# A change to a kernel

A Trainium2 kernel in raw Bass. Each change is traced through the code before it is run; then its result is given, and at the end why.

## The inputs

From the reference program:

~~~python
D_MODEL = 1024
BATCH = 1
SEQ = 256
DEPTH = 2
CTX_LEN = 256
GRID_W = 64
EPS = 1e-6
ROPE_BASE = 10000.0
Q_BLOCK = 128
MLA_HEADS = 8
MLA_Q_RANK = 384
MLA_KV_RANK = 256
MLA_NOPE = 64
MLA_ROPE = 32
MLA_V = 64
MLA_SCALE = (MLA_NOPE + MLA_ROPE) ** -0.5
GLA_HEADS = 4
GLA_DK = 64
GLA_DV = 128
GLA_GATE_RANK = 16
GLA_GATE_TAU = 16.0
GLA_CHUNK = 64
GLA_QK_W = GLA_HEADS * GLA_DK
GLA_V_W = GLA_HEADS * GLA_DV
NA_HEADS = 8
NA_HEAD_DIM = 64
NA_KH = 8
NA_KW = 16
NA_W = NA_HEADS * NA_HEAD_DIM
NA_SCALE = NA_HEAD_DIM ** -0.5
FFN_HIDDEN = ((8 * D_MODEL + 3 * 256 - 1) // (3 * 256)) * 256
N_BRANCH = 3
MLA_OUT_W = MLA_HEADS * MLA_V
A_SPLITS = (MLA_Q_RANK, MLA_KV_RANK, MLA_ROPE)
B_SPLITS = (GLA_QK_W, GLA_QK_W, GLA_V_W, GLA_V_W, GLA_GATE_RANK, GLA_GATE_RANK)
C_SPLITS = (NA_W, NA_W, NA_W)
GROUP_SPLITS = (sum(A_SPLITS), sum(B_SPLITS), sum(C_SPLITS), N_BRANCH * D_MODEL)
IN_WIDTH = sum(GROUP_SPLITS)
_first_inputs = first_inputs
HEAD_DIM = 64
WINDOW = 128
def setup_inputs(seed=0):
    out = dict(first_inputs(seed))
    for name, value in second_inputs(seed + 1).items():
        if name != "x":
            out[name + "_2"] = value
    return out
def setup_inputs(seed=0):
    import zlib
    import numpy as np
    out = dict(_drawn_inputs(seed))
    spreads = {}
    factors = {'diff_subln_g_2': 8.0, 'swa_sink_2': 8.0}
    for name, (base, spread) in spreads.items():
        noise = np.random.default_rng([zlib.crc32(name.encode()), seed]).standard_normal(out[name].shape)
        drawn = base * np.exp(spread * noise) if base else spread * noise
        out[name] = __import__('jax').numpy.asarray(drawn.astype(out[name].dtype))
    for name, factor in factors.items():
        out[name] = (out[name] * factor).astype(out[name].dtype)
    return out
~~~

## The kernel

This version passes the check below. Parts that the changes do not touch are left out, as marked.

~~~python
import math
from contextlib import ExitStack, contextmanager
import numpy as np
import concourse.bass as bass
from concourse import mybir
F32, F32R, BF16, I32 = mybir.dt.float32, mybir.dt.float32r, mybir.dt.bfloat16, mybir.dt.int32
ALU, ACT, AX = mybir.AluOpType, mybir.ActivationFunctionType, mybir.AxisListType
P = 128
D, KD = 1024, 8
S, T = 256, 512
L = 2
QR, KVR, NOPE, ROPE, HD = 384, 256, 64, 32, 64
# ... lines 13 to 82 left out
    def tick(self, label=None, by=1):
        self.count += by
        if label is not None:
            self.marks[label] = (self.count, 0, 1)
        return self.sem, by
    def mark(self, label):
        self.marks[label] = (self.count, 0, 1)
    def at(self, label, turn=None):
        if self.known is None:
            return self.sem, 1
        base, per, n = self.known[label]
        if turn is None:
            return self.sem, base + per * (n - 1)
        return self.sem, turn * per + base if per else base
def program(nc, a, out, known):
    signals = {}
    with ExitStack() as stack:
# ... lines 100 to 116 left out
        pe_done, act_done = signal("pe_done"), signal("act_done")
        dve_done, pool_done = signal("dve_done"), signal("pool_done")
# ... lines 119 to 131 left out
        def at(offset, name, shape, dt=F32):
            n = int(np.prod(shape[1:])) * (2 if dt == BF16 else 4)
            t = nc.alloc_sbuf_tensor_at(name, shape, dt, offset=offset)
            return t, offset + ((n + 31) // 32) * 32
# ... lines 136 to 148 left out
        eps = sb("eps", [P, 3])
# ... lines 150 to 159 left out
        modt, _ = at(y_at, "modt", [P, 48 * P])
        gates, _ = at(y_at - 3 * T * 4, "gates", [P, 3, T])
# ... lines 162 to 166 left out
        psum = stack.enter_context(nc.psum_tensor("psum", [P, 8, 512], F32))
        bank = [psum[:, b, :] for b in range(8)]
# ... lines 169 to 184 left out
        ytok, _ = at(y_at + 4 * T * 4, "ytok", [P, 4, 512])
        downs, _ = at(o_att, "downs", [P, 5, T])
        rt, _ = at(y_at + 8 * T * 4, "rt", [P, S])
        st8, _ = at(y_at + 9 * T * 4, "st8", [P, 16])
# ... lines 189 to 194 left out
        ktok, _ = at(y_at + 8 * T * 4, "ktok", [P, 4, S])
# ... lines 196 to 198 left out
        expc, _ = at(y_at + 10 * T * 4, "expc", [P, 2, T])
        o_t = o
        lr, _ = at(o_t, "lr", [P, T])
        gtmp, o = at(o_t + 2048, "gtmp", [P, 512])
        attm, o = at(o, "attm", [P, 512])
        state, _ = at(y_at - 2 * T * 4, "state", [P, 2, 2, S])
# ... lines 205 to 209 left out
        nk, o = at(o, "nk", [P, 4, T])
# ... lines 211 to 213 left out
        nst, o = at(o, "nst", [P, 16])
# ... lines 215 to 221 left out
        yl, _ = at(y_at, "yl", [P, 12, T], F32R)
        h_n, _ = at(scratch, "h_n", [P, 3, T])
# ... lines 224 to 231 left out
        subln, o = at(o, "subln", [P, L, P])
# ... lines 233 to 240 left out
        apt, o = at(o, "apt", [P, 2, S])
        ast, o = at(o, "ast", [P, 24])
        ytok2, _ = at(y_at + 14 * S * 4, "ytok2", [P, 2, D])
        ed, o = at(o, "ed", [P, 2, T])
        top = max(top, o)
        f2, _ = at(y_at, "f2", [P, 14, S])
# ... lines 247 to 252 stand in the diff
            name, l_ = tag
            return 24 * l_ + 8 * ("ffn1", "out2", "ffn2").index(name)
# ... lines 255 to 284 left out
        def line(*panels):
            first = len(sizes)
            segments.append((1, first, list(panels)))
            sizes.extend(s for s, _ in panels)
            return first
        def loop(turns, *panels):
            first = len(sizes)
            segments.append((turns, first, list(panels)))
            sizes.extend(s for _ in range(turns) for s, _ in panels)
# ... lines 294 to 343 left out
        def split_act(act, p0, per=0, it=0, turns=1):
# ... lines 345 to 351 left out
            act.activation(whi[slot][:, 0:size], raw[slot][:, 0:size], ACT.Copy).then_inc(hi_ready, 1)
# ... lines 353 to 390 left out
        def act_squares(act, tag, srcs, cols, eps_i, n_feat, bk, ready):
# ... lines 392 to 397 left out
            act.activation(stat[:, cols], bank[bk][:, cols], ACT.Sqrt, bias=eps[:, eps_i:eps_i + 1],
                           scale=1.0 / n_feat).then_inc(*act_done.tick((tag, "std")))
        def dve_rstd(dve, tag, cols):
            dve.wait_ge(*act_done.at((tag, "std")))
            dve.reciprocal(stat[:, cols], stat[:, cols]).then_inc(*dve_done.tick((tag, "rstd")))
            dve.wait_ge(*dve_done.at((tag, "rstd")))
# ... lines 404 to 412 left out
        def _(pe):
# ... lines 414 to 453 left out
            def generic_t(l_tag, p, toks, g0, banks=(4, 5, 6, 7)):
# ... lines 455 to 463 left out
                    else:
                        m.then_inc(*pe_done.tick((l_tag, "mm", g)))
# ... lines 466 to 496 stand in the diff
                for i, t in enumerate(toks):
                    for b in range(n_tiles // 4):
# ... lines 499 to 505 left out
            def ffn(tag, p0, t0, cols, last=False, fresh=None):
                if fresh is not None:
                    pe.wait_ge(*dve_done.at((fresh, "rstd")))
# ... lines 509 to 548 left out
            for l in range(L):
# ... lines 550 to 616 left out
                raw_items = mla_items(l)
# ... lines 618 to 632 left out
                items = [dict(nk=nk, dv=64, scores=mla_scores(hd, q, k0, nk), p=lambda j: pr[:, j % 2, :],
                              pt=lambda j: prt[:, j % 2, :],
# ... lines 635 to 753 left out
                na_list = sorted(raw_items, key=lambda x: (x[1], x[0]))
                items = [dict(nk=n_, dv=64, scores=na_scores(hd, q, k0, n_), p=lambda j: npr[:, j % 2, :],
                              pt=lambda j: nprt[:, j % 2, :],
# ... lines 757 to 823 left out
            for l in range(L):
                for which in (1, 2):
                    if which == 2:
# ... lines 827 to 864 left out
                        def diff_scores(hd, q):
                            def run(b, b2):
                                for c in range(2):
                                    m = pe.matmul((b, b2)[c][:, 0:S], f2[64 * c:64 * c + 64, hd, P * q:P * q + P],
# ... lines 869 to 876 left out
                        items = [dict(nk=S, dv=P, diff=True, scores=diff_scores(hd, q), p=lambda j: ap_[:, j % 2, :],
                                      pt=lambda j: apt[:, j % 2, :], v=[dvt[:, c, P * hd:P * hd + P] for c in range(2)])
                                 for hd in range(4) for q in range(2)]
                        items += [dict(nk=S, dv=64, scores=swa_scores(hd, q), p=lambda j: ap_[:, j % 2, :],
                                       pt=lambda j: apt[:, j % 2, :],
                                       v=[dvt[:, c, 512 + 64 * (hd // 4):576 + 64 * (hd // 4)] for c in range(2)])
                                  for hd in range(8) for q in range(2)]
                        attend(tg, items, lambda n: None)
# ... lines 885 to 887 left out
                        stage(pe, "pe", tg, ("att2", l))
# ... lines 889 to 916 left out
        def _(act):
# ... lines 918 to 923 left out
            for v in range(2):
                m = act.activation(ch[:, :, v], sq[:, 0, 8 * v:8 * v + 8], ACT.Copy)
# ... lines 926 to 929 left out
            def norm_hi(tag, nk, src, dst, parts, rdy):
                for k in range(nk):
                    act.wait_ge(*dve_done.at((tag, "t", k)))
                    for cols, bias in parts(k):
                        if bias is None:
                            m = act.activation(dst(k, cols), src(k, cols), ACT.Copy)
                        else:
                            m = act.activation(dst(k, cols), src(k, cols), ACT.Identity, bias=bias)
# ... lines 938 to 944 stand in the diff
                        act.wait_ge(*dve_done.at((tag, "max", n)))
                        if it_.get("diff"):
# ... lines 947 to 969 stand in the diff
                    step(p, per, it, turns)
                    act.wait_ge(panel_used, it * per + (p + 1))
# ... lines 972 to 975 left out
                    act.activation(hidh[:, s_, c, :], hidf[:, c, :], ACT.Copy).then_inc(hid_hi, 1)
# ... lines 977 to 990 left out
            for l in range(L):
# ... lines 992 to 1012 left out
                for name, n_, c_, off, bk, dst in (("q", 3, slice(0, TM), 0, 6, qdh), ("kv", 2, slice(0, T), 3, 5, kvh)):
                    t2 = (tg, name)
                    act.wait_ge(*dve_done.at((tg, "ev", 5)))
                    for k in range(n_):
# ... lines 1017 to 1019 left out
                    act.wait_ge(*pe_done.at((t2, "sum", n_ - 1)))
                    act.activation(stat[:, c_], bank[bk][:, c_], ACT.Sqrt, bias=eps[:, 0:1],
                                   scale=1.0 / (P * n_)).then_inc(*act_done.tick((t2, "std")))
                    for k in range(n_):
                        act.wait_ge(*dve_done.at((t2, "t", k)))
                        act.activation(dst[:, k, c_], downs[:, off + k, c_], ACT.Copy).then_inc(*act_done.tick((t2, "hi", k)))
                raw_items = mla_items(l)
                per = len(raw_items) // HEADS
                def q_evac(hd):
# ... lines 1029 to 1032 left out
                    act.activation(qt[0:QH, hd % 2, 0:TM], bank[6][0:QH, 0:TM], ACT.Copy, scale=MLA_SCALE
# ... lines 1034 to 1036 left out
                def hook(n):
                    if n % per == 1 and n // per + 1 < HEADS:
                        q_evac(n // per + 1)
# ... lines 1040 to 1046 stand in the diff
                tg = ("gla", l)
                p0 = base["gla", l]
                stage(act, "act", tg, ("mla", l))
                for j in range(5):
                    step(p0 + j)
                for t in range(4):
                    act.wait_ge(*dve_done.at((tg, "negabs", t)))
                    act.activation(expc[:, 0, :], gtmp[:], ACT.Exp).then_inc(*act_done.tick((tg, "zexp", t)))
                    act.wait_ge(*act_done.at((tg, "zexp", t)))
                    act.activation(expc[:, 1, :], expc[:, 0, :], ACT.Ln, bias=1.0).then_inc(*act_done.tick((tg, "ln", t)))
                    act.wait_ge(*dve_done.at((tg, "la", t)))
                for d, dn in enumerate("fb"):
# ... lines 1059 to 1062 left out
                    for f in range(2):
                        act.wait_ge(*pe_done.at((dt_, "cum", f)))
                        act.activation(expc[:, f, :], bank[4 + f], ACT.Exp).then_inc(*act_done.tick((dt_, "expp", f)))
                        act.activation(kinv[:, f, :], bank[4 + f], ACT.Exp, scale=-1.0).then_inc(*act_done.tick((dt_, "expn", f)))
                    for t in range(4):
                        act.wait_ge(*pe_done.at((dt_, "rem", t)))
                        act.activation(kend[:, t, :], bank[6 + t % 2][:, 0:S], ACT.Exp).then_inc(*act_done.tick((dt_, "rem", t)))
# ... lines 1070 to 1077 left out
                for i in range(OT):
                    if i:
                        act.wait_ge(*act_done.at((tg, "ss", i - 1, 3)))
                    for hd in range(4):
                        act.activation(expc[:, 0, P * hd:P * hd + P], bank[i][:, P * hd:P * hd + P], ACT.Square,
                                       accum_out=gst[:, 4 * i + hd:4 * i + hd + 1]).then_inc(*act_done.tick((tg, "ss", i, hd)))
                act.wait_ge(*act_done.at((tg, "ss", OT - 1, 3)))
                act.activation(gst[:, 0:4 * OT], gst[:, 0:4 * OT], ACT.Sqrt, bias=eps[:, 0:1], scale=1.0 / P
# ... lines 1086 to 1094 left out
                na_list = sorted(raw_items, key=lambda x: (x[1], x[0]))
                def turned(i):
                    act.wait_ge(*pe_done.at((tg, "turn", i)))
                    act.activation(y[:, 8:12, P * i:P * i + P], bank[6].rearrange("p (c n) -> p c n", c=4), ACT.Copy
                                   ).then_inc(*act_done.tick((tg, "turned", i)))
                def na_hook(n):
# ... lines 1101 to 1107 stand in the diff
                tg = ("merge", l)
                p0 = base["merge", l]
                stage(act, "act", tg, ("na", l))
                for k in range(12):
                    m = act.activation(yh[:, k, 0:TM], y[:, k, 0:TM], ACT.Copy)
# ... lines 1113 to 1130 left out
                for k in range(8):
                    act.activation(xh[:, k, 0:TM], mf[:, k, 0:TM], ACT.Copy).then_inc(*act_done.tick((tg, "mh", k)))
# ... lines 1133 to 1153 left out
            act.activation(ast[:, 0:2 * L], ast[:, 0:2 * L], ACT.Exp).then_inc(*act_done.tick("lam exp"))
            act_squares(act, "final", [h[:, k, 0:S] for k in range(8)], slice(0, S), 0, D, 6, lambda k: None)
            for k in range(8):
                act.wait_ge(*dve_done.at(("final", "t", k)))
                act.activation(xh[:, k, 0:S], h[:, k, 0:S], ACT.Copy).then_inc(*act_done.tick(("final", "hi", k)))
            end("act", "block2")
            prev = "block2"
            def layer_norm_act(tg):
                act.wait_ge(*pe_done.at((tg, "mean", 7)))
                act.activation(rtmp[:, 0, :], bank[ln_bank(tg)][:, 0:S], ACT.Copy, scale=1.0 / D
# ... lines 1164 to 1166 left out
                for k in range(8):
                    act.wait_ge(*dve_done.at((tg, "t", k)))
                    act.activation(xh[:, k, 0:S], h[:, k, 0:S], ACT.Identity, bias=col("ln_b_2", ln_col(tg) + k)
                                   ).then_inc(*act_done.tick((tg, "hi", k)))
            for l in range(L):
                for which in (1, 2):
                    if which == 2:
# ... lines 1174 to 1176 left out
                            step(base[tg] + j)
                        end("act", tg)
# ... lines 1179 to 1189 stand in the diff
                        for i in range(2):
                            for hd in range(4):
# ... lines 1192 to 1200 stand in the diff
                                g = 2 * i + b
                                act.wait_ge(*pe_done.at(((tg, "y"), "turn", g)))
                                act.activation(xh[:, 4 * b:4 * b + 4, P * i:P * i + P], bank[6 + g % 2].rearrange("p (c n) -> p c n", c=4),
                                               ACT.Copy).then_inc(*act_done.tick((tg, "turned hi", g)))
                        end("act", tg)
                        tg = ("out2", l)
                        stage(act, "act", tg, ("att2", l))
# ... lines 1208 to 1223 left out
        def _(dve):
# ... lines 1225 to 1243 left out
            def modulated_norm(tg, l, tile0, cols_n):
                w = "norm1_w" if tile0 == 0 else "norm2_w"
                for v in range(2):
                    m = dve.scalar_tensor_tensor(mul[:, v, :], mod[:, 2 * l + v, tile0 + 8:tile0 + 16], 1.0,
                                                 par[:, PAR[w][0] + 8 * l:PAR[w][0] + 8 * l + 8], ALU.add, ALU.mult)
# ... lines 1249 to 1251 left out
                for k in range(9):
                    if k < 8:
                        if k >= 3:
                            dve.wait_ge(*dve_done.at((tg, "lo", k - 3)))
                        for kind, c in KINDS[:cols_n // S]:
                            m = dve.scalar_tensor_tensor(h_n[:, k % 3, c], h[:, k, c], mul[:, kind, k:k + 1], stat[:, c],
                                                         ALU.mult, ALU.mult)
                        m.then_inc(*dve_done.tick((tg, "t", k)))
                    if k:
                        j = k - 1
                        dve.wait_ge(*act_done.at((tg, "hi", j)))
                        for kind, c in KINDS[:cols_n // S]:
# ... lines 1264 to 1286 stand in the diff
                            dve.wait_ge(*dve_done.at((tag, "m0", n)))
                            dve.tensor_scalar(it_["st"](n, 0), it_["st"](n, 0), it_["sink"], -1.0, ALU.max, ALU.mult
                                              ).then_inc(*dve_done.tick((tag, "max", n)))
                        else:
                            dve.tensor_reduce(it_["st"](n, 0), b[:, 0:it_["nk"]], AX.X, ALU.max, negate=True
                                              ).then_inc(*dve_done.tick((tag, "max", n)))
                    if 1 <= n <= N and items[n - 1].get("diff"):
                        j = n - 1
                        it_ = items[j]
                        dve.wait_ge(*act_done.at((tag, "exp", j)))
                        dve.reciprocal(it_["st2"](j, 2), it_["st2"](j, 2)).then_inc(*dve_done.tick((tag, "r", j)))
# ... lines 1298 to 1300 left out
                        dve.tensor_tensor(it_["st"](j, 3), it_["st"](j, 3), it_["neglam"], ALU.mult)
                        dve.tensor_scalar(it_["p"](j), it_["e"](j)[:, 0:S], it_["st"](j, 2), None, ALU.mult
                                          ).then_inc(*dve_done.tick((tag, "a0", j)))
# ... lines 1304 to 1316 stand in the diff
                            dve.wait_ge(*act_done.at((tag, "sink", j)))
                            dve.tensor_tensor(it_["st"](j, 2), it_["st"](j, 2), it_["st"](j, 3), ALU.add
                                              ).then_inc(*dve_done.tick((tag, "den", j)))
                            dve.wait_ge(*dve_done.at((tag, "den", j)))
# ... lines 1321 to 1327 stand in the diff
                    step(p, per, it, turns)
                    dve.wait_ge(silu_done, it * nstep + (t + 1))
                    if t >= 2:
                        dve.wait_ge(hid_hi, it * nstep + (t - 1))
                    dve.tensor_tensor(hidf[:, c, :], sg[:, c, :], bank[4 + c][:, S:2 * S], ALU.mult).then_inc(hid_done, 1)
# ... lines 1333 to 1354 left out
            for l in range(L):
# ... lines 1356 to 1403 left out
                def rope(dst, rot, label):
                    dve.tensor_tensor(rt[R, :], rot, sin1, ALU.mult)
                    dve.tensor_tensor(dst, dst, cos1, ALU.mult).then_inc(*dve_done.tick((label, "c")))
# ... lines 1407 to 1410 left out
                for name, n_, c_, off, hi_, lo_, w in (("q", 3, slice(0, TM), 0, qdh, qdl, "mla_q_norm_w"),
# ... lines 1412 to 1414 left out
                    for k in range(n_):
                        dve.scalar_tensor_tensor(downs[:, off + k, c_], downs[:, off + k, c_], col(w, n_ * l + k), stat[:, c_],
                                                 ALU.mult, ALU.mult).then_inc(*dve_done.tick((t2, "t", k)))
                    for k in range(n_):
# ... lines 1419 to 1425 left out
                raw_items = mla_items(l)
                per = len(raw_items) // HEADS
# ... lines 1428 to 1437 left out
                def hook(n):
                    if n % per == 1 and n // per + 1 < HEADS:
                        heads(n // per + 1)
# ... lines 1441 to 1447 stand in the diff
                    dve_done.mark(((tg, "y"), "ready", i))
                turn_evac((tg, "y"), range(OT), lambda i, b, src: dve.tensor_copy(y[:, 0:4, P * i:P * i + P], src))
# ... lines 1450 to 1454 left out
                for j in range(5):
                    step(p0 + j)
                    n = (2, 2, 4, 4, 1)[j]
                    for i in range(n):
                        product(dve, tg, p0 + j, i, n, g)
                        b = bank[4 + g % 4]
                        if j == 0:
                            m = dve.tensor_scalar(gq[:, i, :], b, 64 ** -0.5, None, ALU.mult)
# ... lines 1463 to 1470 left out
                for t in range(4):
# ... lines 1472 to 1475 left out
                    dve.scalar_tensor_tensor(gtmp[:], la[:, t, :], 2.0, zb, ALU.mult, ALU.subtract).then_inc(*dve_done.tick((tg, "negabs", t)))
# ... lines 1477 to 1480 left out
                for d, dn in enumerate("fb"):
# ... lines 1482 to 1486 left out
                    for f in range(2):
                        dve.wait_ge(*act_done.at((dt_, "expp", f)))
                        dve.tensor_tensor(qdec[:, f, :], gq[:, f, :], expc[:, f, :], ALU.mult)
                        dve.wait_ge(*act_done.at((dt_, "expn", f)))
                        m = dve.tensor_tensor(kinv[:, f, :], gk[:, f, :], kinv[:, f, :], ALU.mult)
                    m.then_inc(*dve_done.tick((dt_, "kinv")))
                    for t in range(4):
                        dve.wait_ge(*act_done.at((dt_, "rem", t)))
                        dve.tensor_tensor(kend[:, t, :], kend[:, t, :], ktok[:, t, :], ALU.mult).then_inc(*dve_done.tick((dt_, "kend", t)))
# ... lines 1496 to 1506 left out
                    for n, chunk in enumerate(order):
# ... lines 1508 to 1513 left out
                        for f in range(2):
                            for b in range(2):
                                q = slice(64 * b, 64 * b + 64)
                                m = dve.scalar_tensor_tensor(state[q, (n + 1) % 2, f, P * b:P * b + P], state[q, n % 2, f, P * b:P * b + P],
                                                             expc[q, f, c_:c_ + 1], bank[4 + n % 2][q, P * f:P * f + P], ALU.mult, ALU.add)
# ... lines 1519 to 1522 left out
                dve.reciprocal(gst[:, 0:4 * OT], gst[:, 0:4 * OT]).then_inc(*dve_done.tick((tg, "grstd")))
                dve.wait_ge(*dve_done.at((tg, "grstd")))
                for i in range(OT):
                    for hd in range(4):
                        m = dve.scalar_tensor_tensor(gv[:, i, P * hd:P * hd + P], bank[i][:, P * hd:P * hd + P],
                                                     gst[:, 4 * i + hd:4 * i + hd + 1], gln[:, l, :], ALU.mult, ALU.mult)
# ... lines 1529 to 1531 left out
                    dve.tensor_tensor(gv[:, i, :], gv[:, i, :], la[:, i, :], ALU.mult).then_inc(*dve_done.tick(((tg, "y"), "ready", i)))
# ... lines 1533 to 1540 left out
                for j in range(6):
                    step(p0 + j)
                    n = 2 if j < 4 else 4
                    for i in range(n):
                        product(dve, tg, p0 + j, i, n, g)
                        b = bank[4 + g % 4]
                        if j < 2:
                            m = dve.tensor_scalar(nq[:, 2 * j + i, 0:TM], b[:, 0:TM], HD ** -0.5, None, ALU.mult)
# ... lines 1549 to 1553 left out
                        g += 1
                na_list = sorted(raw_items, key=lambda x: (x[1], x[0]))
# ... lines 1556 to 1562 stand in the diff
                def pre_y(j):
                    if j % HEADS == 0 and j:
                        dve.wait_ge(*pe_done.at((tg, "turn", j // HEADS - 1)))
                attend(tg, items, pre_y=pre_y)
# ... lines 1567 to 1575 left out
                with repeat(dve, 8) as it:
# ... lines 1577 to 1580 left out
                    dve.tensor_tensor(mt[:, 0, c], gates[:, 0, c], bank[3][:, c], ALU.mult)
                    dve.tensor_tensor(mt[:, 1, c], gates[:, 1, c], bank[4][:, c], ALU.mult).then_inc(*dve_done.tick((tg, "ab")))
                    step(p0 + 2, 3, it, 8)
                    dve.wait_ge(panel_used, it * 3 + (p0 + 3))
                    dve.tensor_tensor(mt[:, 2, c], gates[:, 2, c], bank[5][:, c], ALU.mult)
# ... lines 1586 to 1596 left out
                for j in range(4):
                    step(base[tg] + j)
                    for i in range(2):
                        g = 2 * j + i
                        product(dve, tg, base[tg] + j, i, 2, g)
                        for kind, cc in KINDS[:TM // S]:
                            m = dve.scalar_tensor_tensor(h[:, g, cc], bank[4 + g % 4][:, cc], mod[:, 2 * l + kind, 16 + g:17 + g],
                                                         h[:, g, cc], ALU.mult, ALU.add)
# ... lines 1605 to 1610 left out
                for part in range(TM // S):
# ... lines 1612 to 1616 left out
                    for k in range(8):
                        cc = KINDS[part][1]
                        dve.scalar_tensor_tensor(h[:, k, cc], bank[k // 2][:, S * (k % 2):S * (k % 2) + S],
                                                 mod[:, 2 * l + part, 40 + k:41 + k], h[:, k, cc], ALU.mult, ALU.add
# ... lines 1621 to 1627 left out
            dve.tensor_scalar(ang[:, 2, :], ang[:, 2, :], const2("inv"), None, ALU.mult).then_inc(*dve_done.tick("ang"))
# ... lines 1629 to 1635 left out
            for n in range(2):
                dve.tensor_scalar(rtmp[:, 1, :], ang[:, 2, :], 1.0 / TWO_PI, 0.25 * n, ALU.mult, ALU.add).then_inc(*dve_done.tick(("u", n)))
# ... lines 1638 to 1641 left out
                for i, c_ in enumerate((P1, P2, P3)):
                    dve.scalar_tensor_tensor(ang[:, n, :], rtmp[:, 1, :], -c_, src, ALU.mult, ALU.add).then_inc(*dve_done.tick(("less", n, i)))
# ... lines 1644 to 1650 left out
            for l in range(L):
                for c_ in range(2):
                    dve.tensor_tensor(ltmp(l, c_), lamv[:, l, 2 * c_, :], lamv[:, l, 2 * c_ + 1, :], ALU.mult
                                      ).then_inc(*dve_done.tick(("lam", l, c_)))
                    dve.wait_ge(*dve_done.at(("lam", l, c_)))
                    dve.tensor_reduce(ast[:, 2 * l + c_:2 * l + c_ + 1], ltmp(l, c_), AX.X, ALU.add
                                      ).then_inc(*dve_done.tick("lam dots" if (l, c_) == (L - 1, 1) else None))
            dve.wait_ge(*act_done.at("lam exp"))
            for l in range(L):
                lambda_init = 0.8 - 0.6 * math.exp(-0.3 * l)
                dve.scalar_tensor_tensor(lam[:, l:l + 1], ast[:, 2 * l + 1:2 * l + 2], -lambda_init, ast[:, 2 * l:2 * l + 1],
                                         ALU.add, ALU.subtract)
                dve.tensor_scalar(subln[:, l, :], subln[:, l, :], 1.0 - lambda_init, None, ALU.mult).then_inc(*dve_done.tick(("lam", l)))
            dve_rstd(dve, "final", slice(0, S))
            for k in range(9):
                if k < 8:
                    dve.scalar_tensor_tensor(h[:, k, 0:S], h[:, k, 0:S], col("final_norm_w", k), stat[:, 0:S], ALU.mult, ALU.mult
# ... lines 1668 to 1674 left out
            def layer_norm_dve(tg):
# ... lines 1676 to 1679 left out
                for k in range(9):
                    if k < 8:
                        dve.scalar_tensor_tensor(h[:, k, 0:S], h[:, k, 0:S], col("ln_g_2", ln_col(tg) + k), stat[:, 0:S], ALU.mult, ALU.mult
# ... lines 1683 to 1688 left out
            for l in range(L):
                for which in (1, 2):
                    if which == 2:
# ... lines 1692 to 1695 left out
                        for j in range(9):
                            step(p0 + j)
                            n = 3 if j == 8 else 2
                            for i in range(n):
# ... lines 1700 to 1711 left out
                                dve.tensor_scalar(dst, src, sc, None, ALU.mult).then_inc(*dve_done.tick((tg, "ev", g)))
                                g += 1
                        for i in range(13):
                            dve.wait_ge(*pe_done.at((tg, "rot", i)))
                            dve.tensor_tensor(rtmp[:, i % 2, :], bank[i % 2][:, 0:S], sin2[:], ALU.mult)
                            dve.tensor_tensor(f2[:, i, :], f2[:, i, :], cos2[:], ALU.mult).then_inc(*dve_done.tick((tg, "cos", i)))
# ... lines 1718 to 1720 left out
                        dve.tensor_copy(f2[:, 13, :], bank[2][:, 0:S]).then_inc(*dve_done.tick((tg, "swap")))
                        end("dve", tg)
# ... lines 1723 to 1731 stand in the diff
                                 for hd in range(4) for q in range(2)]
                        items += [dict(nk=S, dv=64, st=st, sink=sink[:, l, hd:hd + 1], bias=cst2[:, o_ + S * q:o_ + S * q + S],
                                       bias_cols=(0, S), y=ytok2[:, q, 512 + 64 * hd:576 + 64 * hd])
# ... lines 1735 to 1746 stand in the diff
                            dst = slice(4 * b, 4 * b + 4)
                            return dve.tensor_tensor(xl[:, dst, P * i:P * i + P], src, xh[:, dst, P * i:P * i + P].bitcast(F32), ALU.subtract)
# ... lines 1749 to 1751 left out
                        stage(dve, "dve", tg, ("att2", l))
                        dve_done.mark((tg, "ml"))
                        dve.wait_ge(*pool_done.at((("ffn1", l), "h", 7)))
                        for j in range(4):
                            step(base[tg] + j)
                            for i in range(2):
                                g = 2 * j + i
                                product(dve, tg, base[tg] + j, i, 2, g)
                                dve.scalar_tensor_tensor(h[:, g, 0:S], h[:, g, 0:S], ALPHA, bank[4 + g % 4][:, 0:S], ALU.mult, ALU.add
# ... lines 1761 to 1773 left out
                    for k in range(8):
                        dve.scalar_tensor_tensor(h[:, k, 0:S], h[:, k, 0:S], 2 * ALPHA, bank[k // 2][:, S * (k % 2):S * (k % 2) + S],
                                                 ALU.mult, ALU.add).then_inc(*dve_done.tick((tg, "u", k)))
# ... lines 1777 to 1785 left out
        def _(pool):
# ... lines 1787 to 1789 left out
            pool.memset(eps[:, 0:1], EPS1)
            pool.memset(eps[:, 1:2], EPS2)
            pool.memset(eps[:, 2:3], 4 * EPS2)
# ... lines 1793 to 1815 left out
            for l in range(L):
# ... lines 1817 to 1855 left out
                pool.wait_ge(*bias_loaded.at(("bias", l)))
                pool.wait_ge(lo_ready_pool, p0 + 2)
                for r in range(2):
# ... lines 1859 to 1862 left out
                    pool.affine_select(b[:, :, 16:64], b[:, :, 16:64], pattern=[[0, 48], [-1, 48]], compare_op=ALU.is_ge, fill=NEG,
                                       base=-9, channel_multiplier=1).then_inc(*pool_done.tick((tg, "bias", r)))
                    pool.wait_ge(*pool_done.at((tg, "bias", r)))
# ... lines 1866 to 1903 left out
        def _(sp):
# ... lines 1905 to 1989 left out
def kernel(**inputs):
# ... lines 1991 to 2000 left out
    _, known = build(None)
    nc, _ = build(known)
    return run_bass_kernel_spmd(nc, [arrays], core_ids=[0]).results[0]["out"]
~~~

## The check

Each version is built for the chip and then run in the instruction-level simulator with its race detector on. The run must end, and the outputs must be finite and agree with the reference within bounds. A version can fail by a data race, a semaphore race, a deadlock, NaN or inf, wrong values, a read of memory that it has not written, or a refusal by the build. The simulator fills memory that was never written with NaN and refuses most reads of bytes that still belong to an earlier tile.

## Change 1, to the kernel above

~~~diff
--- before.py
+++ after.py
@@ -247,6 +247,12 @@
         assert top <= nc.sbuf_usable_end, (top, nc.sbuf_usable_end)
         def prd(j):
             return ed[:, j % 2, :]
+        def score_banks(n):
+            return bank[n % 3], bank[(6, 7, 3)[n % 3]]
+        def turned_at(tag, j, nk):
+            return bank[4][:, S * (j % 2):S * (j % 2) + nk] if tag[0] == "att2" else bank[3 + j % 2][:, 0:nk]
+        def out_at(dv):
+            return bank[5][:, 0:dv]
         def ln_bank(tag):
             return 2 if tag[0] == "out2" else 6
         def ln_col(tag):
@@ -466,31 +472,32 @@
                 return g0 + len(toks)
             def attend(tag, items, prep):
                 N = len(items)
-                for n in range(N + 2):
+                for n in range(N + 3):
                     if n < N:
                         prep(n)
                         it_ = items[n]
-                        if n >= 2:
-                            pe.wait_ge(*act_done.at((tag, "exp", n - 2)))
-                        m = it_["scores"](bank[n % 2], bank[6 + n % 2]) if it_.get("diff") else it_["scores"](bank[n % 2])
+                        if n >= 3:
+                            pe.wait_ge(*act_done.at((tag, "exp", n - 3)))
+                        m = it_["scores"](*score_banks(n)) if it_.get("diff") else it_["scores"](score_banks(n)[0])
                         m.then_inc(*pe_done.tick((tag, "s", n)))
-                    if 1 <= n <= N:
-                        j = n - 1
+                    if 2 <= n <= N + 1:
+                        j = n - 2
                         pe.wait_ge(*(act_done if not items[j].get("diff") else dve_done).at((tag, "exp", j)))
-                        if j >= 2:
-                            pe.wait_ge(*act_done.at((tag, "pt", j - 2)))
+                        lag = 1 if tag[0] == "att2" else 2
+                        if j >= lag:
+                            pe.wait_ge(*act_done.at((tag, "pt", j - lag)))
                         for c in range(items[j]["nk"] // P):
-                            m = pe.transpose(bank[2 + j % 2][:, c * P:(c + 1) * P],
+                            m = pe.transpose(turned_at(tag, j, items[j]["nk"])[:, c * P:(c + 1) * P],
                                              items[j]["p"](j)[:, c * P:(c + 1) * P], ident)
                         m.then_inc(*pe_done.tick((tag, "t", j)))
-                    if n >= 2:
-                        j = n - 2
+                    if n >= 3:
+                        j = n - 3
                         pe.wait_ge(*act_done.at((tag, "pt", j)))
-                        if j >= 2:
-                            pe.wait_ge(*dve_done.at((tag, "y", j - 2)))
+                        if j >= 1:
+                            pe.wait_ge(*dve_done.at((tag, "y", j - 1)))
                         nkt = items[j]["nk"] // P
                         for c in range(nkt):
-                            m = pe.matmul(bank[4 + j % 2][:, 0:items[j]["dv"]], items[j]["pt"](j)[:, c * P:(c + 1) * P],
+                            m = pe.matmul(out_at(items[j]["dv"]), items[j]["pt"](j)[:, c * P:(c + 1) * P],
                                           items[j]["v"][c], start=c == 0, stop=c == nkt - 1)
                         m.then_inc(*pe_done.tick((tag, "o", j)))
             def turn_y(tag, toks, src, n_tiles=4, engine=None):
@@ -938,7 +945,7 @@
                     m.then_inc(*act_done.tick((tag, "hi", k)))
             def attend(tag, items, hooks=lambda n: None):
                 N = len(items)
-                for n in range(N + 1):
+                for n in range(N + 2):
                     if n < N:
                         hooks(n)
                         it_ = items[n]
@@ -947,23 +954,23 @@
                             if n >= 2:
                                 act.wait_ge(*dve_done.at((tag, "exp", n - 2)))
                             for c in range(2):
-                                m = act.activation(it_["e"](n)[:, S * c:S * c + S], bank[n % 2 + 6 * c][:, 0:S], ACT.Exp,
+                                m = act.activation(it_["e"](n)[:, S * c:S * c + S], score_banks(n)[c][:, 0:S], ACT.Exp,
                                                    bias=it_["st"](n, c), accum_out=it_["st"](n, 2 + c))
                         else:
                             if n >= 2:
                                 act.wait_ge(*pe_done.at((tag, "t", n - 2)))
-                            m = act.activation(it_["p"](n), bank[n % 2][:, 0:it_["nk"]], ACT.Exp,
+                            m = act.activation(it_["p"](n), score_banks(n)[0][:, 0:it_["nk"]], ACT.Exp,
                                                bias=it_["st"](n, 0), accum_out=it_["st"](n, 2))
                         m.then_inc(*act_done.tick((tag, "exp", n)))
                         if it_.get("sink") is not None:
                             act.activation(it_["st"](n, 3), it_["sink"], ACT.Exp, bias=it_["st"](n, 0)
                                            ).then_inc(*act_done.tick((tag, "sink", n)))
-                    if n >= 1:
-                        j = n - 1
+                    if n >= 2:
+                        j = n - 2
                         act.wait_ge(*pe_done.at((tag, "t", j)))
                         if j >= 2:
                             act.wait_ge(*pe_done.at((tag, "o", j - 2)))
-                        act.activation(items[j]["pt"](j), bank[2 + j % 2][:, 0:items[j]["nk"]], ACT.Copy
+                        act.activation(items[j]["pt"](j), turned_at(tag, j, items[j]["nk"]), ACT.Copy
                                        ).then_inc(*act_done.tick((tag, "pt", j)))
             def ffn(tag, p0, t0, last=False):
                 def hidden(c, p, per, it, t, nstep, s_, turns):
@@ -1040,7 +1047,7 @@
                         if n // per + 1 == 4:
                             step(p0 + 5)
                 items = [dict(nk=n_, p=lambda j, n_=n_: pr[:, j % 2, 0:n_], pt=lambda j, n_=n_: prt[:, j % 2, 0:n_],
-                              st=lambda j, c: st8[:, 4 * (j % 3) + c:4 * (j % 3) + c + 1]) for _, _, _, n_ in raw_items]
+                              st=lambda j, c: st8[:, 4 * (j % 4) + c:4 * (j % 4) + c + 1]) for _, _, _, n_ in raw_items]
                 attend(tg, items, hook)
                 step(p0 + 6)
                 end("act", tg)
@@ -1101,7 +1108,7 @@
                     if n % HEADS == 5 and n >= HEADS:
                         turned(n // HEADS - 1)
                 items = [dict(nk=n_, p=lambda j, n_=n_: npr[:, j % 2, 0:n_], pt=lambda j, n_=n_: nprt[:, j % 2, 0:n_],
-                              st=lambda j, c: nst[:, 4 * (j % 3) + c:4 * (j % 3) + c + 1]) for _, _, _, n_ in na_list]
+                              st=lambda j, c: nst[:, 4 * (j % 4) + c:4 * (j % 4) + c + 1]) for _, _, _, n_ in na_list]
                 attend(tg, items, na_hook)
                 turned(OT - 1)
                 end("act", tg)
@@ -1179,11 +1186,11 @@
                         tg = ("att2", l)
                         stage(act, "act", tg, ("win2", l))
                         items = [dict(nk=S, diff=True, p=lambda j: ap_[:, j % 2, 0:S], e=lambda j: ap_[:, j % 2, :],
-                                      pt=lambda j: apt[:, j % 2, :], st=lambda j, c: ast[:, 4 * (j % 3) + c:4 * (j % 3) + c + 1])
+                                      pt=lambda j: apt[:, j % 2, :], st=lambda j, c: ast[:, 4 * (j % 4) + c:4 * (j % 4) + c + 1])
                                  for _ in range(8)]
                         items = [dict(i_, e=lambda j: prd(j)) for i_ in items]
                         items += [dict(nk=S, p=lambda j: ap_[:, j % 2, 0:S], pt=lambda j: apt[:, j % 2, :], sink=sink[:, l, hd:hd + 1],
-                                       st=lambda j, c: ast[:, 4 * (j % 3) + c:4 * (j % 3) + c + 1])
+                                       st=lambda j, c: ast[:, 4 * (j % 4) + c:4 * (j % 4) + c + 1])
                                   for hd in range(8) for _ in range(2)]
                         attend(tg, items)
                         act.wait_ge(*dve_done.at((tg, "y", 7)))
@@ -1192,9 +1199,9 @@
                                 if i or hd:
                                     act.wait_ge(*act_done.at((tg, "ss", i, hd - 1) if hd else (tg, "ss", 0, 3)))
                                 act.activation(rtmp[:, 0, 0:P], ytok2[:, i, P * hd:P * hd + P], ACT.Square,
-                                               accum_out=ast[:, 12 + 4 * i + hd:13 + 4 * i + hd]).then_inc(*act_done.tick((tg, "ss", i, hd)))
+                                               accum_out=ast[:, 16 + 4 * i + hd:17 + 4 * i + hd]).then_inc(*act_done.tick((tg, "ss", i, hd)))
                         act.wait_ge(*act_done.at((tg, "ss", 1, 3)))
-                        act.activation(ast[:, 12:20], ast[:, 12:20], ACT.Sqrt, bias=eps[:, 1:2], scale=1.0 / P
+                        act.activation(ast[:, 16:24], ast[:, 16:24], ACT.Sqrt, bias=eps[:, 1:2], scale=1.0 / P
                                        ).then_inc(*act_done.tick((tg, "std")))
                         for i in range(2):
                             for b in range(2):
@@ -1264,23 +1271,23 @@
                             m = dve.scalar_tensor_tensor(xl[:, j, c], h_n[:, j % 3, c], mod[:, 2 * l + kind, tile0 + j:tile0 + j + 1],
                                                          xh[:, j, c].bitcast(F32), ALU.add, ALU.subtract)
                         m.then_inc(*dve_done.tick((tg, "lo", j)))
-            def attend(tag, items, hook=lambda n: None, pre=None, pre_y=lambda j: None):
+            def attend(tag, items, hook=lambda n: None, pre_y=lambda j: None):
                 N = len(items)
-                for n in range(N + 2):
+                for n in range(N + 3):
                     if n < N:
                         hook(n)
                         it_ = items[n]
                         dve.wait_ge(*pe_done.at((tag, "s", n)))
-                        b = bank[n % 2]
+                        b, b2 = score_banks(n)
                         if it_.get("bias") is not None:
                             c0, c1 = it_["bias_cols"]
                             dve.tensor_tensor(b[:, c0:c1], b[:, c0:c1], it_["bias"], ALU.add).then_inc(*dve_done.tick((tag, "biased", n)))
                             dve.wait_ge(*dve_done.at((tag, "biased", n)))
-                        if n >= 3:
-                            dve.wait_ge(*dve_done.at((tag, "y", n - 3)))
+                        if n >= 4:
+                            dve.wait_ge(*dve_done.at((tag, "y", n - 4)))
                         if it_.get("diff"):
                             dve.tensor_reduce(it_["st"](n, 0), b[:, 0:S], AX.X, ALU.max, negate=True)
-                            dve.tensor_reduce(it_["st"](n, 1), bank[6 + n % 2][:, 0:S], AX.X, ALU.max, negate=True
+                            dve.tensor_reduce(it_["st"](n, 1), b2[:, 0:S], AX.X, ALU.max, negate=True
                                               ).then_inc(*dve_done.tick((tag, "max", n)))
                         elif it_.get("sink") is not None:
                             dve.tensor_reduce(it_["st"](n, 0), b[:, 0:it_["nk"]], AX.X, ALU.max).then_inc(*dve_done.tick((tag, "m0", n)))
@@ -1304,13 +1311,13 @@
                         dve.wait_ge(*dve_done.at((tag, "a0", j)))
                         dve.scalar_tensor_tensor(it_["p"](j), it_["e"](j)[:, S:2 * S], it_["st"](j, 3), it_["p"](j), ALU.mult, ALU.add
                                                  ).then_inc(*dve_done.tick((tag, "exp", j)))
-                    if n >= 2:
-                        j = n - 2
+                    if n >= 3:
+                        j = n - 3
                         it_ = items[j]
                         pre_y(j)
                         if it_.get("diff"):
                             dve.wait_ge(*pe_done.at((tag, "o", j)))
-                            dve.tensor_copy(it_["y"], bank[4 + j % 2][:, 0:it_["dv"]]).then_inc(*dve_done.tick((tag, "y", j)))
+                            dve.tensor_copy(it_["y"], out_at(it_["dv"])).then_inc(*dve_done.tick((tag, "y", j)))
                             continue
                         dve.wait_ge(*act_done.at((tag, "exp", j)))
                         if it_.get("sink") is not None:
@@ -1321,7 +1328,7 @@
                         dve.reciprocal(it_["st"](j, 2), it_["st"](j, 2)).then_inc(*dve_done.tick((tag, "r", j)))
                         dve.wait_ge(*dve_done.at((tag, "r", j)))
                         dve.wait_ge(*pe_done.at((tag, "o", j)))
-                        dve.tensor_scalar(it_["y"], bank[4 + j % 2][:, 0:64], it_["st"](j, 2), None, ALU.mult
+                        dve.tensor_scalar(it_["y"], out_at(64), it_["st"](j, 2), None, ALU.mult
                                           ).then_inc(*dve_done.tick((tag, "y", j)))
             def ffn(tag, p0, t0, last=False):
                 def hidden(c, p, per, it, t, nstep, s_, turns):
@@ -1441,7 +1448,7 @@
                         if n // per + 1 == 4:
                             step(p0 + 5)
                 items = [dict(nk=n_, dv=64, y=ytok[:, q, 64 * hd:64 * hd + 64],
-                              st=lambda j, c: st8[:, 4 * (j % 3) + c:4 * (j % 3) + c + 1]) for hd, q, _, n_ in raw_items]
+                              st=lambda j, c: st8[:, 4 * (j % 4) + c:4 * (j % 4) + c + 1]) for hd, q, _, n_ in raw_items]
                 attend(tg, items, hook)
                 step(p0 + 6)
                 for i in range(OT):
@@ -1556,7 +1563,7 @@
                 dve.wait_ge(*pool_done.at((tg, "bias", 1)))
                 items = [dict(nk=n_, dv=64, y=nytok[:, 0, 64 * hd:64 * hd + 64],
                               bias=nbias[:, hd, 2 - 2 * q:6 - 2 * q, :] if q < 2 else None, bias_cols=(0, S),
-                              st=lambda j, c: nst[:, 4 * (j % 3) + c:4 * (j % 3) + c + 1]) for hd, q, _, n_ in na_list]
+                              st=lambda j, c: nst[:, 4 * (j % 4) + c:4 * (j % 4) + c + 1]) for hd, q, _, n_ in na_list]
                 for i_ in items:
                     if i_["bias"] is not None:
                         i_["bias"] = i_["bias"].rearrange("p a b -> p (a b)")
@@ -1723,9 +1730,9 @@
                         tg = ("att2", l)
                         stage(dve, "dve", tg, ("win2", l))
                         def st(j, c):
-                            return ast[:, 4 * (j % 3) + c:4 * (j % 3) + c + 1]
+                            return ast[:, 4 * (j % 4) + c:4 * (j % 4) + c + 1]
                         def st2(j, c):
-                            return ast[:, 4 * (j % 3) + c:4 * (j % 3) + c + 2]
+                            return ast[:, 4 * (j % 4) + c:4 * (j % 4) + c + 2]
                         o_ = CONST["band"][0] - N_CONST1
                         items = [dict(nk=S, dv=P, diff=True, st=st, st2=st2, neglam=lam[:, l:l + 1], e=prd,
                                       p=lambda j: ap_[:, j % 2, 0:S], y=ytok2[:, q, P * hd:P * hd + P])
@@ -1735,12 +1742,12 @@
                                   for hd in range(8) for q in range(2)]
                         attend(tg, items)
                         dve.wait_ge(*act_done.at((tg, "std")))
-                        dve.reciprocal(ast[:, 12:20], ast[:, 12:20]).then_inc(*dve_done.tick((tg, "rstd")))
+                        dve.reciprocal(ast[:, 16:24], ast[:, 16:24]).then_inc(*dve_done.tick((tg, "rstd")))
                         dve.wait_ge(*dve_done.at((tg, "rstd")))
                         for i in range(2):
                             for hd in range(4):
                                 v = ytok2[:, i, P * hd:P * hd + P]
-                                m = dve.scalar_tensor_tensor(v, v, ast[:, 12 + 4 * i + hd:13 + 4 * i + hd], subln[:, l, :], ALU.mult, ALU.mult)
+                                m = dve.scalar_tensor_tensor(v, v, ast[:, 16 + 4 * i + hd:17 + 4 * i + hd], subln[:, l, :], ALU.mult, ALU.mult)
                             m.then_inc(*dve_done.tick(((tg, "y"), "ready", i)))
                         def write(i, b, src):
                             dve.wait_ge(*act_done.at((tg, "turned hi", 2 * i + b)))
~~~

### Trace

**Step 1. The hunks.**
- H1: new helpers. `score_banks(n)` gives banks (0,6), (1,7), (2,3). `turned_at` gives a half of bank 4 for "att2", else bank 3 or 4. `out_at` gives bank 5.
- H2: PE `attend` runs N+3 trips: scores n, transpose n-2, PV matmul n-3; waits on exp n-3, pt j-lag, y j-1.
- H3, H4: ACT `attend` runs N+2 trips; the pt copy moves to j = n-2; reads use the helpers.
- H5 to H7: ACT `st` slots go from `j % 3` to `j % 4` in `st8`, `nst`, `ast`.
- H8: subln sums move from `ast[:, 12:20]` to `ast[:, 16:24]`.
- H9 to H11: DVE `attend` runs N+3 trips, drops `pre`, waits on y n-4, reads `out_at` at j = n-3.
- H12 to H15: DVE `st`, `st2` and subln columns follow the ACT side.

**Step 2. Columns.** Slot 3 covers columns 12..15. `st8` and `nst` are `[P, 16]`; `ast` is `[P, 24]` and 16:24 fits. `st2(3, 2)` is 14:16. The writer `accum_out=ast[:, 16 + 4 * i + hd...]` fills 16..23 before the Sqrt. No allocation grows. The three printed DVE `attend` calls pass no `pre`.

**Step 3. Plain items, deadlock?** Program orders:
- PE trip n: s(n) needs exp n-3; t(n-2) needs exp n-2, pt n-4; o(n-3) needs pt n-3, y n-4.
- ACT trip n: exp n needs max n, t n-2; pt(n-2) needs t n-2, o n-4.
- DVE trip n: max n needs s n, y n-4; y(n-3) needs exp n-3, o n-3.

Trips 0, 1: s0, s1, max0, max1, exp0, exp1. Trip 2: s2, t0, then exp2 (t0 done), pt0. Trip 3: s3 (exp0), t1, o0 (pt0 from ACT trip 2), y0. Trip 4: s4, t2 (pt0), o1 (pt1, y0). Each wait points to an earlier trip, or to s or t, which precede o in the same PE trip. Last trips: t(N-1) at n=N+1, pt(N-1) at ACT n=N+1, o and y at n=N+2. No cycle.

**Step 4. Plain items, buffers.** Score bank n%3: s(n) waits exp n-3, which waited on max n-3, so both readers are finished. Banks 3/4 (mla, na): t(j) waits pt j-2, the last reader of the same bank; pt(j) and t(j+1) lie in different banks. Bank 5: `pe.wait_ge(*dve_done.at((tag, "y", j - 1)))` precedes the `start=c == 0` matmul. `p` slot n%2: exp n waits t n-2. `pt` slot: waits o j-2. Stat slot n%4: max n waits y n-4, and exp n waits max n. With slot 3 rotation the later y would have clashed; `% 4` matches n-4.

**Step 5. att2, bank 4 in halves.** The Trainium skill, "PSUM — Partial Sum Buffer", states that two engines collide on one bank and quadrant even at disjoint columns. Can t(j) overlap the ACT read pt(j-1) of the other half? `lag = 1` makes t(j) wait pt j-1, and pt(j) waits t(j). The accesses alternate strictly. Does lag 1 block? t(n-2) needs pt(n-3), issued in ACT trip n-1 and needing t(n-3), o(n-5), both earlier. Transposes do not accumulate, so cleared written-bits in the other half leave its data readable.

**Step 6. Diff items, banks.** Pairs (0,6), (1,7), (2,3) avoid 4 and 5. ACT ticks exp n on the c=1 activation; ScalarE queues are strict FIFO by the same page, and s(n+3) waits on that tick. DVE reads both banks before tick max n, which ACT waits on before its own reads. `e` slot n%2: ACT waits DVE exp n-2.

**Step 7. Diff items, the `p` slot.** DVE writes `it_["p"](j)` = `ap_[:, j % 2]` at trip j+1. The previous reader is PE t(j-2). Before, t(j-2) ran in PE trip j-1, ahead of s(j), and DVE had waited on s(j) and s(j+1). Now t(j-2) runs in PE trip j, after s(j) and before s(j+1). Example j=2: PE order s2, t0, s3. DVE trip 3 waits `pe_done.at((tag, "s", n))` with n=3, whose count exceeds the tick of t0, then writes p(2). `pe_done` is one counter, so the wait covers t0. j=7: DVE trip 8 waits s8, as N = 8 + 16 = 24; t5 precedes it in PE trip 7. The write stays ordered. Lines 1298 to 1300 are left out.

**Step 8. Diff items, deadlock and seam.** t(j) needs DVE exp j (DVE trip j+1), which needs s(j+1) and ACT exp j; PE issues s(j+1) a trip before t(j). ACT exp n needs DVE exp n-2 from trip n-1. DVE trip n-1 then blocks on o(n-4) only after that tick. Seam: exp 8 writes `ap_` slot 0 after t6; DVE p(8) does not exist, and DVE p(6) preceded t6. exp 9 waits t7, which waited DVE exp 7. Stat slot of j=7 (columns 12..15) is reused at n=11 after y7.

**Step 9. na hooks.** `nytok[:, 0, ...]` is reused per token tile. `pre_y(8)` now runs in DVE trip 11 and waits PE turn 0. ACT `turned(0)` runs at n=13 and waits the same turn. The PE `prep` that issues the turn is left out. Constraints from printed lines: y7 is now issued in DVE trip 10 and needs o7 in PE trip 10, so a turn waiting on y7 must sit at PE trip 11 or later; before it could sit at trip 10. y8 is needed by o9 in PE trip 12, so the turn must precede that; before, y8 was needed by o10, also in trip 12. The window narrows from trips 10..12 to 11..12. If at trip 12: s12 comes after the turn, which needs y7 only, and DVE trip 11 needs s11 only, so it closes. The diff leaves `n % HEADS == 5` and the PE hook unchanged.

**Step 10. mla hooks.** `q_evac` reads bank 6, which plain items never touch. The PE prep and `heads` are left out, so their other banks cannot be listed. The old attend held banks 0..5; the new plain path holds the same 0..5, leaving 6 and 7 free. `qt` slot `hd % 2` is read by scores, still issued at trip n after `prep(n)`. ACT hook at trip n precedes pt(n-2), needed by o(n-2) in PE trip n+1, later than before, which loosens the chain.

**Step 11. Stage entry and exit.** Bank 3 was a transpose target and is now also written by s2; every bank was already in use in its stage. The att2 turn into banks 6, 7 waits y-ready, which follows DVE `attend`, long after exp 6 and exp 7. The ACT Square waits y7. The mla turn follows marks set after DVE `attend`.

**Step 12. Weighing.** The printed lines show no unordered access and no cycle. The riskiest new accesses are the shared bank 4, closed by `lag = 1`, and the DVE write of `p(j)`, closed by the wait on s(j+1). The open risk is the unprinted na turn position, a deadlock if it sits at trip 10. The forecast is a pass.

Verdict before the run: it passes the check (chance of passing: 70 in 100).

### Result

The version passed the check.

## Why change 1 passed

A near version failed with a data race:

~~~text
PsumBankConflict: PSUM bank conflict (core 0): DVE READ(psum) and the earlier PE WRITE(psum) both use PSUM bank 5, partitions 0-31, and nothing orders them: the earlier instruction is PE instruction #896 and engine DVE is only synchronized with PE instructions through #889.
Prior Instruction I-725 :  PE Matmult out=[dt.float32@psum_set+2688:[[4096, 128], [1, 64]]] in=[dt.float32@vtok_79_set+1536:[[2048, 128], [1, 64]], dt.float32@prt_88_set+896:[[1024, 128], [1, 128]]] start_tensor_calc=False stop_tensor_calc=True tile_size=(128, 128) tile_position=(0, 0)  update:S[pe_done]++1
[cut]
~~~

From that version to this one (the hunks that bear on the fault; one other is left out):

~~~diff
--- before.py
+++ after.py
@@ -252,6 +252,6 @@
         def turned_at(tag, j, nk):
             return bank[4][:, S * (j % 2):S * (j % 2) + nk] if tag[0] == "att2" else bank[3 + j % 2][:, 0:nk]
-        def out_at(j, dv):
-            return bank[5][:, P * (j % 4):P * (j % 4) + dv]
+        def out_at(dv):
+            return bank[5][:, 0:dv]
         def ln_bank(tag):
             return 2 if tag[0] == "out2" else 6
@@ -484,6 +484,7 @@
                         j = n - 2
                         pe.wait_ge(*(act_done if not items[j].get("diff") else dve_done).at((tag, "exp", j)))
-                        if j >= 2:
-                            pe.wait_ge(*act_done.at((tag, "pt", j - 2)))
+                        lag = 1 if tag[0] == "att2" else 2
+                        if j >= lag:
+                            pe.wait_ge(*act_done.at((tag, "pt", j - lag)))
                         for c in range(items[j]["nk"] // P):
                             m = pe.transpose(turned_at(tag, j, items[j]["nk"])[:, c * P:(c + 1) * P],
@@ -493,9 +494,9 @@
                         j = n - 3
                         pe.wait_ge(*act_done.at((tag, "pt", j)))
-                        if j >= 4:
-                            pe.wait_ge(*dve_done.at((tag, "y", j - 4)))
+                        if j >= 1:
+                            pe.wait_ge(*dve_done.at((tag, "y", j - 1)))
                         nkt = items[j]["nk"] // P
                         for c in range(nkt):
-                            m = pe.matmul(out_at(j, items[j]["dv"]), items[j]["pt"](j)[:, c * P:(c + 1) * P],
+                            m = pe.matmul(out_at(items[j]["dv"]), items[j]["pt"](j)[:, c * P:(c + 1) * P],
                                           items[j]["v"][c], start=c == 0, stop=c == nkt - 1)
                         m.then_inc(*pe_done.tick((tag, "o", j)))
@@ -1328,5 +1329,5 @@
                         dve.wait_ge(*dve_done.at((tag, "r", j)))
                         dve.wait_ge(*pe_done.at((tag, "o", j)))
-                        dve.tensor_scalar(it_["y"], out_at(j, 64), it_["st"](j, 2), None, ALU.mult
+                        dve.tensor_scalar(it_["y"], out_at(64), it_["st"](j, 2), None, ALU.mult
                                           ).then_inc(*dve_done.tick((tag, "y", j)))
             def ffn(tag, p0, t0, last=False):
~~~

The deeper pipeline leaves the PV output a single bank, `bank[5][:, 0:dv]`. It is safe because PE waits `dve_done.at((tag, "y", j - 1))` before o(j) and DVE waits `pe_done.at((tag, "o", j))` before reading, so the two engines alternate on bank 5.

The rule comes from the Trainium skill, "PSUM — Partial Sum Buffer": two engines on one bank and quadrant collide even at disjoint columns, with wrong reads and status 1004. The message applies the same rule.

The near version cut bank 5 into four slots, `P * (j % 4)`, and waited only on y(j-4). That guards the address but not the bank. I-725 writes at offset 2688 = 5·512 + 128, so bank 5, slot j % 4 = 1, 64 columns. Its operand `prt` at 896 = 512 + 384 is slot 1, chunk 3, of the mla attention. The message cuts off the DVE side. It is likely `dve.tensor_scalar(it_["y"], out_at(j, 64), ...)` for the item before, which waits only on its own o, while o(j) was free to start.

The near version also waited on pt(j-2) for the two halves of bank 4 in "att2". That is the same pattern, likely a second conflict (not run that far). `lag = 1` removes it here.

On a chip. No chip run of this version is shown, and a pass in the simulator leaves that open.

The trace in hindsight. Step 4 (bank 5) decided it, and Step 5 (bank 4) covered the likely second conflict; Step 12 left bank 5 out of its riskiest accesses.

False:
- Step 3, "Each wait points to an earlier trip, or to s or t": y(n-3) waits on o(n-3), and exp n on max n, in trip n.
- Step 9, "needs s11 only": DVE trip 11 also waits on turn 0 and o8.
- Step 10, "later than before": old ACT trip n copied pt(n-1), needed by o(n-1) in PE trip n+1, the same trip.

Steps 9 and 10 rested on left-out hooks; the pass settles the na-turn deadlock doubt. Step 5's "do not accumulate" is stated only for 1- or 2-byte transposes.

To carry over. When a deeper pipeline packs several in-flight items into column slices of one PSUM bank, check that each PE write waits on the other engine's latest read of that bank, not on the last read of the same columns.
